# A change to a kernel

A Trainium2 kernel in raw Bass. Each change is traced through the code before it is run; then its result is given, and at the end why.

## The inputs

From the reference program:

~~~python
D_MODEL = 1024
BATCH = 1
SEQ = 128
DEPTH = 2
DEC_BATCH = 1
DEC_SEQ = 128
PAST_LEN = 128
GRID_W = 64
HEAD_DIM = 64
ROPE_THETA = 10000.0
ROPE_FREQS = HEAD_DIM // 4
Q_BLOCK = 128
RMS_EPS = 1e-6
N_EVEN = (DEPTH + 1) // 2
N_ODD = DEPTH // 2
A_Q_HEADS = 8
A_KV_HEADS = 2
A_GROUP = A_Q_HEADS // A_KV_HEADS
B_HEADS = 4
B_V_DIM = 2 * HEAD_DIM
A_Q_W = A_Q_HEADS * HEAD_DIM
A_KV_W = A_KV_HEADS * HEAD_DIM
B_QK_W = B_HEADS * 2 * HEAD_DIM
B_V_W = B_HEADS * B_V_DIM
AB_IN = A_Q_W + 2 * A_KV_W + 2 * B_QK_W + B_V_W
AB_OUT = A_Q_W + B_V_W
AB_SPLITS = (A_Q_W, A_Q_W + A_KV_W, A_Q_W + 2 * A_KV_W, A_Q_W + 2 * A_KV_W + B_QK_W,
             A_Q_W + 2 * A_KV_W + 2 * B_QK_W)
C_HEADS = 16
C_WIDTH = C_HEADS * HEAD_DIM
NA_ROWS = 8
NA_COLS = 16
N_EXPERTS = 16
N_GROUPS = 4
EXPERTS_PER_GROUP = N_EXPERTS // N_GROUPS
TOP_K = 2
D_EXPERT = 1024
kernel_name = 'hybrid_diffusion_prefix_step'
F32 = jnp.float32
~~~

The reference program's inputs, by name, type and shape:

~~~text
x_prompt: float32 [1, 128, 1024]
x_sample: float32 [1, 128, 1024]
cache_a_k: float32 [1, 1, 128, 2, 64]
cache_a_v: float32 [1, 1, 128, 2, 64]
cache_b_k: float32 [1, 1, 128, 4, 2, 64]
cache_b_v: float32 [1, 1, 128, 4, 128]
cache_c_k: float32 [1, 1, 128, 16, 64]
cache_c_v: float32 [1, 1, 128, 16, 64]
c: float32 [1, 1024]
c_ctx: float32 [1024]
w_mod: float32 [2, 1024, 6144]
b_mod: float32 [2, 6144]
norm_mix: float32 [2, 1024]
norm_ffn: float32 [2, 1024]
w_in_ab: float32 [1, 1024, 2304]
w_out_ab: float32 [1, 1024, 1024]
a_q_norm: float32 [1, 64]
a_k_norm: float32 [1, 64]
b_q_norm: float32 [1, 64]
b_k_norm: float32 [1, 64]
lam_q1: float32 [1, 64]
lam_k1: float32 [1, 64]
lam_q2: float32 [1, 64]
lam_k2: float32 [1, 64]
b_subln: float32 [1, 128]
w_in_c: float32 [1, 1024, 3072]
w_out_c: float32 [1, 1024, 1024]
c_q_norm: float32 [1, 64]
c_k_norm: float32 [1, 64]
c_rpb: float32 [1, 16, 15, 31]
w_router: float32 [1024, 16]
b_router: float32 [16]
w_gate: float32 [2, 16, 1024, 1024]
w_up: float32 [2, 16, 1024, 1024]
w_down: float32 [2, 16, 1024, 1024]
~~~

## The kernel

This version passes the check below. Parts that the changes do not touch are left out, as marked.

~~~python
import numpy as np
import concourse.bass as bass
from concourse import mybir
from contextlib import ExitStack
F32 = mybir.dt.float32
I32 = mybir.dt.int32
ALU = mybir.AluOpType
ACT = mybir.ActivationFunctionType
AX = mybir.AxisListType
D = 1024
P = 128
DC = D // P
TT = 2
LAYERS = 2
HD = 64
# ... lines 16 to 25 left out
UC = 512
SLOTS = 6
# ... lines 28 to 30 left out
MOE_UNITS = 12
GC = 4 * UC
AHEAD = 4
OUTSIDE = AHEAD + 2
# ... lines 35 to 47 left out
        at, n = CONST[name]
# ... lines 49 to 66 left out
    for half, pos in enumerate((np.arange(P) // GRID_W, np.arange(P) % GRID_W)):
# ... lines 68 to 117 left out
def banks_of(l, item):
# ... lines 119 to 127 left out
    if kind == "hT":
        return [("hT", l) + rest + (h,) for h in range(2)]
# ... lines 130 to 138 left out
EMPTIED_BY = {"vecT": "dve", "bT": "dve", "modT": "dve", "T": "act", "S": "act", "PT": "act",
              "O": "dve", "oT": "act", "gb": "act", "wo": "dve", "hk": "act", "rt": "act", "pos": "dve"}
def pt_jobs(l, t, b):
    return 2 if t == 1 and (l == 1 or b < 2) else 1
def squared_cols(l, u):
    return max(0, min(UC, SQUARED[l] - u * UC))
def psum_jobs():
    names = [("vecT",), ("bT",)]
    for l in range(LAYERS):
# ... lines 148 to 156 stand in the diff
        for j in range(2):
            add(*[("S",) + turn(l, j) + (e,) for e in range(2)])
        add(*FILL[l]["scores"])
        for j in range(TURNS):
            t, b = turn(l, j)
            add(*[("PT", t, b, k) for k in range(pt_jobs(l, t, b))])
            if j + 2 < TURNS:
                add(*[("S",) + turn(l, j + 2) + (e,) for e in range(2)])
            add(*FILL[l].get((j,), []))
            add(("O", t, b))
            add(*FILL[l][j])
        names.append(None)
    def engine(name):
        kind = name[0]
        if kind == "hT":
            return ("act", "dve")[name[4]]
        if kind == "qkv":
# ... lines 174 to 177 left out
def build(nc, a):
    ctx = ExitStack()
    with ctx:
        def sb(name, shape, dt=F32):
            return ctx.enter_context(nc.sbuf_tensor(name, shape, dt))
        def sem(name):
            return ctx.enter_context(nc.semaphore(name))
        ring = [sb(f"ring{i}", [P, DC, UC]) for i in range(SLOTS)]
        flat = [r[:, :, :].rearrange("p c n -> p (c n)") for r in ring]
# ... lines 187 to 189 left out
        hT = sb("hT", [P, DC, TT * P])
# ... lines 191 to 228 left out
        bank = [ctx.enter_context(nc.psum_tensor(f"bank{i}", [P, 512], F32)) for i in range(8)]
        sums_bank = bank[0]
        def K(name):
            at, n = CONST[name]
            return const[:, at:at + n]
        lamv = early[:, 0:256].rearrange("p (i d) -> p i d", i=4)
        lamw = early[:, 256:384].rearrange("p (i d) -> p i d", i=2)
        subg = early[:, 384:512]
        qkv = [work[:, 3072 * t:3072 * (t + 1)] for t in range(TT)]
# ... lines 238 to 259 left out
        hT_flat = hT[:, :, :].rearrange("p c n -> p (c n)")
        hgT = hT_flat[:, 0:1024].rearrange("p (c s) -> p c s", c=8)
        hidT = hT_flat[:, 1024:2048].rearrange("p (c s) -> p c s", c=8)
# ... lines 263 to 265 left out
        def htok(t):
            return work[:, 12288 - D * t:13312 - D * t]
        pick = work[:, 13312:13568].rearrange("p (t s) -> p t s", t=2)
        gpick = work[:, 13568:13824].rearrange("p (t s) -> p t s", t=2)
        GT = work[:, 13824:14080].rearrange("p (t q) -> p t q", t=2)
        filled = sem("bank_filled")
        emptied = {"act": sem("bank_emptied_act"), "dve": sem("bank_emptied_dve")}
        last_mod = [sem(f"last_first_mod_loaded{r}") for r in range(2)]
# ... lines 274 to 280 stand in the diff
        ld_x = [sem(f"ld_x{t}") for t in range(TT)]
        ld_cache = [sem(f"ld_cache{l}") for l in range(LAYERS)]
        ld_bias = sem("ld_bias")
        turns = sem("turns")
        out_kv = [sem(f"out_kv{l}") for l in range(LAYERS)]
        out_y = sem("out_y")
        cleared = sem("cleared")
        sig_ready, cond_ready, lam_dot, lam_exp, lam_ready = (
            sem(n) for n in ("sig_ready", "cond_ready", "lam_dot", "lam_exp", "lam_ready"))
        mod_used, mod_emptied, mod_ready, gates_taken = (
            sem(n) for n in ("mod_used", "mod_emptied", "mod_ready", "gates_taken"))
        half_squares = sem("half_squares")
        power_asked, power_taken = sem("power_asked"), sem("power_taken")
        ssq_ready, xn_ready, x_ready = sem("ssq_ready"), sem("xn_ready"), sem("x_ready")
        copied, squares, normed, bias_masked = sem("qkv_copied"), sem("squares"), sem("qk_normed"), sem("bias_masked")
        max_ready, shared, o_ready = (sem(n) for n in ("max_ready", "probs_shared", "o_ready"))
        logit_max, mask_ready, rounds_ready = (sem(n) for n in ("logit_max", "mask_ready", "rounds_ready"))
        dve_step = sem("dve_step")
        M = [{n: sem(f"{n}{l}") for n in (
            "up_done", "picked", "gathered", "hg_ready", "sig_done", "hid_done", "scattered", "y_added",
            "gates_spread", "gates_ready", "kept_loaded0", "kept_loaded1", "gates_picked", "gt_done", "gt_ready", "ht_done", "ht_ready", "yd0_ready", "yd1_ready", "gate_half", "up_half", "down_half", "gate_taken")} for l in range(LAYERS)]
        powers = {}
        for l in range(LAYERS):
            n = SQUARED[l] // HD
            powers["norm", l, 0, 1], powers["norm", l, 0, 0] = ss[:, 1:2], ss[:, 0:1]
            powers["qk", l, 1], powers["qk", l, 0] = hss[:, 32:32 + n], hss[:, 0:n]
            if l == 0:
                powers["sub", 0, 1], powers["sub", 0, 0] = hss[:, 32:36], hss[:, 32:36]
            powers["norm", l, 1, 1], powers["norm", l, 1, 0] = ss[:, 1:2], ss[:, 0:1]
        jobs = [j for j in psum_jobs() if j]
        number = {name: k for k, (name, _) in enumerate(jobs)}
        engine_of = dict(jobs)
        done_at, seen = {}, {"act": 0, "dve": 0}
# ... lines 314 to 319 stand in the diff
                after_loop.update(range(k, k + 7))
            else:
                k += 1
        units = dense_units(0) + dense_units(1)
        N0 = len(dense_units(0))
        unit_no = {u: i for i, u in enumerate(units)}
        def dense_slot(g):
            return (g if g < N0 else g - OUTSIDE) % SLOTS
        MOE_AT = [N0 % SLOTS, dense_slot(len(units))]
        projected = [("qkv", l, u, t) for l in range(LAYERS)
                     for name, _ in jobs if name[0:2] == ("qkv", l) for u, t in [name[2:]] if squared_cols(l, u)]
        def ring_turn(n, k):
            if n == 0:
                return k if k < SLOTS else None if k < SLOTS + AHEAD else k - AHEAD
            return MOE_UNITS - AHEAD + k if k < 4 else None if k < 6 else MOE_UNITS - OUTSIDE + k
        def used(n, k):
            if isinstance(n, int):
                return SLOTS + OUTSIDE + ring_turn(n, k) + 1
            return n * MOE_UNITS + (SLOTS + k + 1)
        def fill(name):
            return number[name] + 1
        def squares_of(name):
            return projected.index(name) + 1
        def read_at(g):
            if units[g][0] == "mod":
                l, group, k = units[g][1:]
# ... lines 346 to 357 left out
        def unit_src(u):
            kind, l, i = u
            w = {"in": w_in[l], "out": w_out[l]}[kind]
            order = "(c p) n -> p c n" if kind == "out" else "(p c) n -> p c n"
# ... lines 362 to 368 left out
        def _(sp):
            def load(g):
                u, slot = units[g], dense_slot(g)
                if u[0] == "mod":
                    l, group, k = u[1:]
                    src = a["w_mod"][l].rearrange("(p r) n -> p r n", r=8)[:, 2 * k:2 * k + 2, GC * group:GC * (group + 1)]
                    sp.dma_start(rows2[slot][:, :, :], src).then_inc(dense_ld[slot], 16)
                else:
                    sp.dma_start(ring[slot][:, :, 0:unit_cols(u)], unit_src(u)).then_inc(dense_ld[slot], 16)
            def experts(l):
                def load(k, at, to, loaded):
                    w, half = [(a["w_gate"], 0), (a["w_gate"], 1), (a["w_up"], 0), (a["w_up"], 1),
                               (a["w_down"], 0), (a["w_down"], 1)][k // 2]
                    flat_w = w[l].rearrange("e k n -> (e k n)")[bass.ds(at, D * D)]
                    order = "(h p r) -> h p r" if k >= 8 else "(p h r) -> h p r"
                    sp.dma_start(to, flat_w.rearrange(order, h=2, p=P)[half]).then_inc(loaded, 16)
                def load_in_turn(k, at, wait):
                    slot = (MOE_AT[l] - OUTSIDE + k) % SLOTS
                    sp.wait_ge(moe_used[l], wait)
                    sp.sem_inc(turns, 1)
                    load(k, at, flat[slot], moe_ld[l][slot])
                def load_early(n, k):
                    o = ring_turn(n, k)
                    slot = (MOE_AT[l] + o) % SLOTS
                    sp.wait_ge(moe_used[l], OUTSIDE + o + 1)
                    load(k, (2 * n + k % 2) * D * D, flat[slot], moe_ld[l][slot])
                def units_of(n, i):
                    at = [sp.snap(i * (2 * D * D) + e * D * D) for e in range(2)]
                    for k in range(MOE_UNITS):
# ... lines 398 to 419 stand in the diff
                    load(k, (k % 2) * D * D, flat[slot], moe_ld[l][slot])
                def load_ahead(e):
                    load(SLOTS + e, e * D * D, ahead[e].rearrange("p c n -> p (c n)"), ahead_ld[l][e])
                def load_kept(e, c, j=None):
                    src = a["w_down"][l].rearrange("e k n -> (e k n)")[e * D * D:(e + 1) * D * D].rearrange("(h p r) -> h p r", h=2, p=P)[0]
                    for half in (0, 1) if j is None else (j,):
                        at = D * c + UC * half
                        sp.dma_start(kept_rows(e, c, half), src[:, at:at + UC]).then_inc(M[l][f"kept_loaded{e}"], 16)
# ... lines 428 to 431 left out
                sp.wait_ge(filled, fill(("S", l) + turn(l, TURNS - 1) + (1,)))
                load_ahead(0)
                load_kept(0, 3)
                sp.wait_ge(filled, fill(("wo", l, 1, 1)))
# ... lines 436 to 438 left out
                if l == 0:
                    sp.wait_ge(filled, fill(("oT", 0, 0)))
                load_kept(1, 3, 0)
                sp.wait_ge(filled, fill(last_value))
# ... lines 443 to 445 left out
                for k in range(free, SLOTS):
                    load_first(k)
                    if k == free + 1:
                        sp.wait_ge(filled, fill(("wo", l, 1, 0)))
# ... lines 450 to 452 left out
                sp.wait_ge(filled, fill(("hT", l, 1, 0, 1)))
                load_kept(1, 2)
                sp.wait_ge(gates_taken, 2 * l + 2)
                sp.wait_ge(filled, fill(("modT", 1, 2 * l)))
# ... lines 457 to 477 left out
            for g in range(N0):
                if g >= SLOTS:
                    sp.wait_ge(*read_at(g - SLOTS))
                if g == 3:
                    sp.dma_start(x[:, 1, :], a["x_sample"][0]).then_inc(ld_x[1], 16)
                    for r in range(2):
                        src = a["w_mod"][0].rearrange("(p r) n -> p r n", r=8)[:, 6 + r, 0:GC]
                        sp.dma_start(rows2[g][:, r, :], src).then_inc(last_mod[r], 16)
                    continue
# ... lines 487 to 493 stand in the diff
                if g < N0 + SLOTS:
                    sp.wait_ge(moe_used[0], more * (PAIRS * MOE_UNITS) + (PAIRS * MOE_UNITS + g - N0 + 1))
                else:
                    sp.wait_ge(*read_at(g - SLOTS))
                load(g)
            experts(1)
            for t, name in ((1, "y_sample"), (0, "y_prompt")):
                for u in range(2):
                    cols = slice(u * UC, (u + 1) * UC)
                    sp.wait_ge(x_ready, 4 * 3 + 2 * (1 - t) + u + 1)
                    sp.dma_start(a[name][:, cols], x[:, t, cols]).then_inc(out_y, 16)
            sp.wait_ge(out_y, 64)
        @block.gpsimd
        def _(pool):
            pool.memset(cond[:, :, :], 0.0).then_inc(cleared, 1)
            pool.memset(gates[:, :, :], 0.0).then_inc(cleared, 1)
            def power(*which):
                v = powers[which]
                pool.wait_ge(power_asked, list(powers).index(which) + 1)
                pool.tensor_tensor(v, v, K("mhalf")[:, 0:v.shape[1]], ALU.pow).then_inc(power_taken, 1)
# ... lines 514 to 532 stand in the diff
                        at, row = (2 + 3 * kind) * D + u * UC, 32 * (2 * kind + u) + 2
                        pool.dma_start(gates[row:row + 1, l, :], a["b_mod"][l:l + 1, at:at + UC]).then_inc(ld_gb, 16)
            pool.dma_start(wr[:, :, :], a["w_router"].rearrange("(p c) e -> p c e", p=P)).then_inc(ld_router, 16)
            pool.dma_start(br[:, :], a["b_router"].partition_broadcast(P)).then_inc(ld_router, 16)
            for l in range(LAYERS):
                if l == 1:
                    power("norm", 1, 0, 1)
                    power("norm", 1, 0, 0)
                    pool.wait_ge(filled, fill(("qkv", 1, 1, 1)))
# ... lines 542 to 544 left out
                    for r in range(2):
                        for r2 in range(2):
                            src = bass.AP(rpb.tensor, rpb.offset + (r2 - r + 7) * 31 + 15 - 63, [[1, 64], [15 * 31, 16], [1, 64]])
                            pool.dma_start(bias[64 * r:64 * r + 64, :, 64 * r2:64 * r2 + 64], src).then_inc(ld_bias, 16)
                power("qk", l, 1)
                power("qk", l, 0)
                pool.wait_ge(normed, 2 * l + 2)
                pool.wait_ge(*emptied_by(("qkv", l, IN_UNITS[l] - 1, 0)))
# ... lines 553 to 556 left out
                for name, at, n in outs:
                    pool.dma_start(a[name], qkv[0][:, at:at + n]).then_inc(out_kv[l], 16)
# ... lines 559 to 566 left out
        def _(pe):
            order = iter(range(len(jobs)))
            def bank_free(name):
                k = number[name]
                assert k == next(order), name
# ... lines 572 to 574 left out
            def arrived(u):
                g = unit_no[u]
                slot = dense_slot(g)
                pe.wait_ge(dense_ld[slot], 16 * len([h for h in range(g + 1) if dense_slot(h) == slot and h != 3]))
                return slot
            def transposes(name, parts):
                b = bank_free(name)
                for i, src in enumerate(parts):
                    ins = pe.transpose(b[:, i * P:(i + 1) * P], src, K("ident"))
                ins.then_inc(filled, 1)
            def mod(l, group, k):
                halves = (l, group, k) == (0, 0, 3)
                w = rows2[3 if halves else arrived(("mod", l, group, k))]
                if k == 0 and 3 * l + group:
# ... lines 589 to 594 stand in the diff
                        if 2 * group + j // 2 in (2, 5):
                            out, cols = sums_bank[rows, :], cols[:, UC * j:UC * (j + 1)]
                        else:
                            out = sums_bank[rows, :].rearrange("m (p c) -> m p c", c=4)
                            cols = cols[:, D * (j // 2):D * (j // 2 + 1)].rearrange("p (q c) -> p q c", c=8)[:, :, 4 * (j % 2):4 * (j % 2) + 4]
                        ins = pe.matmul(out, cond[:, 2 * k + r, :], cols, start=(k, r) == (0, 0), stop=(k, r) == (3, 1),
                                        tile_position=(0, 32 * j))
# ... lines 602 to 607 stand in the diff
                ins.then_inc(filled, 1)
            def norm(l, kind, t):
# ... lines 610 to 618 stand in the diff
                b = bank_free(("qkv", l, u, t))
                for h in range(2):
                    pe.wait_ge(*emptied_by(("hT", l, 0, t, h)))
                for c in range(DC):
                    ins = pe.matmul(b[:, 0:n], hT[:, c, t * P:(t + 1) * P], w[:, c, 0:n], start=c == 0, stop=c == DC - 1)
                ins.then_inc(filled, 1)
            def gate_rows(l, u, t):
# ... lines 626 to 628 left out
                pe.wait_ge(gates_taken, 2 * l + 1 + (number["modT", l, 2] < number["gb", l, u, t]))
                pe.matmul(b[:, :], K("selg")[:, i:i + 1].to_broadcast([P, P]), gates[:, l, :], start=True, stop=True).then_inc(filled, 1)
            def out_project(l, u, t):
# ... lines 632 to 638 left out
                ins.then_inc(filled, 1)
# ... lines 640 to 659 left out
            def scores(l, j):
# ... lines 661 to 669 left out
                banks = [bank_free(("S", l, t, b, e)) for e in range(2)]
                for i in range(2):
                    for e in range(2):
# ... lines 673 to 677 left out
                        if i == 1 and not biased:
                            ins.then_inc(filled, 1)
                    for e in range(2) if biased else ():
                        ins = pe.matmul(banks[e][:, i * nk + P:(i + 1) * nk], K("rev8"), bias[:, 4 * b + 2 * i + e, :],
                                        start=False, stop=True)
                        if i == 1:
                            ins.then_inc(filled, 1)
# ... lines 685 to 692 left out
            def values(l, j):
# ... lines 694 to 698 left out
                if j % BATCHES == 0:
                    pe.wait_ge(*emptied_by(("qkv", l, IN_UNITS[l] - 1, t)))
# ... lines 701 to 722 left out
                ins.then_inc(filled, 1)
            def logits(l, t):
                for h in range(2):
                    pe.wait_ge(*emptied_by(("hT", l, 1, t, h)))
# ... lines 727 to 730 left out
                ins.then_inc(filled, 1)
                for h in range(2):
                    transposes(("hk", l, t, h), [hT[:, 4 * h + i, t * P:(t + 1) * P] for i in range(4)])
            def positions(l):
# ... lines 735 to 744 left out
                pe.matmul(b[:, 32:48], K("ones"), chosen[:, 1, :], start=False, stop=True).then_inc(filled, 1)
# ... lines 746 to 769 left out
            def experts(l):
# ... lines 771 to 788 left out
                def product(n, k, banks, lhs, ready, half_done=None):
                    early = isinstance(n, int)
                    turn_of = ring_turn(n, k) if early else k - OUTSIDE
                    kept = turn_of is None
                    apart = kept and (n, k) == (0, SLOTS + 2)
                    slots = [0, 0] if kept else [(MOE_AT[l] + turn_of + e) % SLOTS for e in range(2)]
                    h = k // 2 % 2
                    for e in range(2):
                        if apart:
                            pe.wait_ge(m[f"kept_loaded{e}"], 128)
                        elif kept:
                            pe.wait_ge(ahead_ld[l][e], 16 * (n + 1))
                        else:
                            pe.wait_ge(moe_ld[l][slots[e]], (0 if early else 32 * n) + 16 * (1 + turn_of // SLOTS))
                    def weights(e, c, j):
                        if apart:
                            return kept_rows(e, c, j)
                        return (ahead[e] if kept else rows4[slots[e]])[:, c, j * UC:(j + 1) * UC]
                    pe.wait_ge(ready, 2 * n + 1 + h)
                    for j in range(2):
                        if (k, j) == (0, 1):
                            pe.wait_ge(ready, 2 * n + 2)
                        for c in range(4):
                            for e in range(2):
                                ins = pe.matmul(bank[banks[j]][64 * e:64 * e + 64, :], lhs[:, 4 * h + c, 64 * e:64 * e + 64],
                                                weights(e, c, j),
                                                start=(h, c) == (0, 0), stop=(h, c) == (1, 3), tile_position=(0, 64 * e))
                                if (j, c) == (1, 3) and not kept:
                                    ins.then_inc(moe_used[l], 1)
                        if early and (n, k, j) == (0, SLOTS, 1):
# ... lines 819 to 839 stand in the diff
                        i = 4 + 2 * u + t
                        pe.matmul(bank[4 + 2 * t + u][:, :], K("selg")[:, i:i + 1].to_broadcast([P, P]), gates[:, l, :],
                                  start=True, stop=True).then_inc(m["gates_spread"], 1)
                def last_scatter(n):
                    for t in (1, 0):
                        for h in range(2):
                            if t == 1:
                                pe.wait_ge(m[f"yd{h}_ready"], n)
                            pe.matmul(bank[4 + 2 * t + h][:, :], GT[:, t, :], yd[:, h * UC:(h + 1) * UC],
                                      start=True, stop=True).then_inc(m["scattered"], 1)
                def hidden_transposed(n, h):
                    pe.wait_ge(m["hid_done"], 2 * n + h + 1)
                    for c in range(4):
                        ins = pe.transpose(bank[4 + h][:, c * P:(c + 1) * P], quarter(hid, h, c), K("ident"))
                    ins.then_inc(m["ht_done"], 1)
                last = number["pos", l]
                before, behind = ([jobs[k][0] for k in range(last - 6, last + 1) if (bank_of(jobs[k][0]) is bank[1]) == first] for first in (True, False))
# ... lines 857 to 860 left out
                pe.sem_inc(moe_used[l], SLOTS + OUTSIDE)
                def pair(n, final=False):
                    product(n, 0, (0, 1), hgT, m["hg_ready"])
# ... lines 864 to 866 left out
                    for t in range(TT):
                        ins = pe.transpose(bank[3][:, t * P:(t + 1) * P], gpick[:, t, :], K("ident"))
                    ins.then_inc(m["gt_done"], 1)
                    product(n, 2, (0, 1), hgT, m["hg_ready"], m["gate_half"])
                    pe.wait_ge(m["gt_ready"], n + 1)
                    if final:
                        pe.wait_ge(m["y_added"], 4 * n + 4)
                        expert_gate_rows(1)
                    product(n, 4, (2, 3), hgT, m["hg_ready"])
# ... lines 876 to 885 stand in the diff
                    if not final:
                        gather(n + 1)
# ... lines 888 to 894 stand in the diff
                if AHEAD > 2:
                    keep_busy(8)
                gather(0, first=True)
                for name in behind:
                    pe.wait_ge(*emptied_by(name))
                pair(0)
                pair(1)
# ... lines 902 to 905 left out
                pair(more * PAIRS + (PAIRS - 1), final=True)
# ... lines 907 to 910 left out
            for name, rows in ((("vecT",), vecs), (("bT",), bvec)):
                n, b = rows.shape[0], bank_free(name)
                for c in range(DC):
                    ins = pe.transpose(b[:, c * n:(c + 1) * n], channels(rows, c), K("ident")[0:n, 0:n])
                ins.then_inc(filled, 1)
            pe.wait_ge(cond_ready, 1)
            for k in range(4):
                mod(0, 0, k)
            for l in range(LAYERS):
                if l == 1:
                    mod(1, 1, 0)
# ... lines 922 to 928 stand in the diff
                    project(l, u, 1)
                attention(l)
                more = experts(l)
        @block.scalar
        def _(act):
            for row, src in ((0, a["c_ctx"]), (1, a["c"]), (2, a["norm_mix"]), (4, a["norm_ffn"])):
                n = 2 if row >= 2 else 1
                src = src.rearrange("(r p) -> r p", p=D) if len(src.shape) == 1 else src
                act.dma_start(vecs[row:row + n, :], src).then_inc(ld_vec, 16)
            act.dma_start(bvec, a["b_mod"].rearrange("l (r p) -> (l r) p", p=D)).then_inc(ld_vec, 16)
            act.dma_start(const[:, 0:NFIRST], a["tables"][:, 0:NFIRST]).then_inc(ld_first, 16)
            def mod(l, group):
                g = 3 * l + group
                act.wait_ge(mod_used, 4 * g + 4)
                if g:
                    act.wait_ge(filled, fill(("modT",) + divmod(g - 1, 3)))
                    act.wait_ge(gates_taken, 2 * l + max(group - 1, 0))
                act.activation(m4[:, :], sums_bank[:, :], ACT.Copy).then_inc(mod_emptied, 1)
            def norm(l, kind, t):
                done = 4 * (2 * l + kind)
                if (kind, t) == (1, 0):
                    for u in range(2):
                        act.wait_ge(x_ready, done - 1 + u)
                        act.activation(xn(1, 0)[:, u * UC:(u + 1) * UC], x[:, 0, u * UC:(u + 1) * UC], ACT.Square,
                                       accum_out=ss[:, 3 * u:3 * u + 1]).then_inc(half_squares if u == 0 else ssq_ready, 1)
                    return
                act.wait_ge(*((ld_x[t], 16) if done == 0 else (x_ready, done - 2 * t)))
                act.activation(xn(kind, t), x[:, t, :], ACT.Square, accum_out=ss[:, t:t + 1]).then_inc(ssq_ready, 1)
            def modulate(l, kind, t):
                act.wait_ge(mod_ready, 2 * l + kind + 1)
                name = ("hT", l, kind, t, 0)
                act.wait_ge(filled, fill(name))
# ... lines 961 to 964 left out
            def router(l, t):
# ... lines 966 to 970 left out
                for h in range(2):
                    name = ("hk", l, t, h)
                    act.wait_ge(filled, fill(name))
                    act.activation(htok(t)[:, h * UC:(h + 1) * UC], bank_of(name)[:, :], ACT.Copy).then_inc(emptied["act"], 1)
            def project(l, u, t):
                name, n, m = ("qkv", l, u, t), unit_cols(("in", l, u)), squared_cols(l, u)
                b = bank_of(name)
                act.wait_ge(filled, fill(name))
                ins = act.activation(qkv[t][:, u * UC:u * UC + n], b[:, 0:n], ACT.Copy)
                if m:
                    ins.then_inc(copied, 1)
                    act.wait_ge(copied, squares_of(name))
                    act.activation(b[:, 0:m], b[:, 0:m], ACT.Square).then_inc(squares, 1)
                else:
                    ins.then_inc(emptied["act"], 1)
            def heads_transposed(l, t):
                own = P * t
                for i in range(2 + K_JOBS[l, t]):
                    name = ("T", l, t, i)
                    act.wait_ge(filled, fill(name))
                    src = bank_of(name)[:, :].rearrange("p (c q) -> p c q", c=4)
# ... lines 992 to 1006 left out
                    act.activation(dst, src, ACT.Copy).then_inc(emptied["act"], 1)
            def exps(l, j):
# ... lines 1009 to 1011 left out
                if j >= 2:
                    pt, pb = turn(l, j - 2)
                    act.wait_ge(filled, fill(("PT", l, pt, pb, pt_jobs(l, pt, pb) - 1)))
# ... lines 1015 to 1020 left out
            def probs_transposed(l, j):
# ... lines 1022 to 1024 left out
                for k in range(pt_jobs(l, t, b)):
                    name = ("PT", l, t, b, k)
                    act.wait_ge(filled, fill(name))
# ... lines 1028 to 1030 left out
            def outputs_transposed(l, t):
                act.wait_ge(filled, fill(("oT", 0, t)))
                act.activation(oT(0, t, 4, 4), bank_of(("oT", 0, t))[:, :], ACT.Copy).then_inc(emptied["act"], 1)
            def spread_gate(l, u, t):
                name = ("gb", l, u, t)
                act.wait_ge(filled, fill(name))
# ... lines 1037 to 1063 left out
            def experts(l):
                m = M[l]
                def gathered(n):
                    for h in range(2):
                        act.wait_ge(m["gathered"], 2 * n + h + 1)
                        act.activation(hgT[:, 4 * h:4 * h + 4, :], bank[h][:, :].rearrange("p (c s) -> p c s", c=4),
                                       ACT.Copy).then_inc(m["hg_ready"], 1)
                def hidden_transposed(n, h):
                    act.wait_ge(m["ht_done"], 2 * n + h + 1)
                    act.activation(hidT[:, 4 * h:4 * h + 4, :], bank[4 + h][:, :].rearrange("p (c s) -> p c s", c=4),
                                   ACT.Copy).then_inc(m["ht_ready"], 1)
                def sigmoid(n, h):
                    if h == 0:
                        act.wait_ge(m["gate_half"], n + 1)
                    else:
                        act.wait_ge(moe_used[l], used(n, 3))
                    act.activation(sg[:, h * UC:(h + 1) * UC], bank[h][:, :], ACT.Sigmoid).then_inc(m["sig_done"], 1)
                def pair(n, final=False):
# ... lines 1082 to 1086 left out
                    if final:
                        for i, (t, u) in enumerate(((1, 0), (1, 1), (0, 0), (0, 1))):
                            act.wait_ge(m["gates_spread"], i + 1)
                            act.activation(gbuf[:, 2 * t + u, :], bank[4 + 2 * t + u][:, :], ACT.Copy).then_inc(m["gates_ready"], 1)
# ... lines 1091 to 1094 left out
                    act.wait_ge(moe_used[l], used(n, 11))
                    act.activation(yd[:, UC:2 * UC], bank[7][:, :], ACT.Copy).then_inc(m["yd1_ready"], 1)
# ... lines 1097 to 1135 left out
        def _(dve):
# ... lines 1137 to 1141 left out
            def ask(which, n):
                v = powers[which]
                dve.tensor_scalar(v, v, 1.0 / n, EPS, ALU.mult, ALU.add).then_inc(power_asked, 1)
            def taken(which):
                dve.wait_ge(power_taken, list(powers).index(which) + 1)
            def mod(l, group):
                name = ("modT", l, group)
                dve.wait_ge(filled, fill(name))
# ... lines 1150 to 1163 left out
                if group != 1:
                    dve.wait_ge(*emptied_by(name))
                    dst, g0 = modc[:, l, 1 if group == 0 else 3, :, :], 16 + 8 * group + 8 * l
                    dve.scalar_tensor_tensor(out=dst, in0=dst, scalar=1.0, in1=vT[:, g0:g0 + 8].unsqueeze(1).to_broadcast([P, TT, DC]),
                                             op0=ALU.add, op1=ALU.mult).then_inc(mod_ready, 1)
            def norm_asked(l, kind, t):
                if (kind, t) == (1, 0):
# ... lines 1171 to 1173 left out
                    dve.scalar_tensor_tensor(out=ss[:, 0:1], in0=ss[:, 3:4], scalar=1.0 / D, in1=ss[:, 2:3], op0=ALU.mult, op1=ALU.add).then_inc(power_asked, 1)
# ... lines 1175 to 1180 left out
            def modulate(l, kind, t):
                dve.wait_ge(mod_ready, 2 * l + kind + 1)
                name = ("hT", l, kind, t, 1)
                dve.wait_ge(filled, fill(name))
# ... lines 1185 to 1189 left out
            def largest_logit(l, t):
                name = ("rt", l, t)
                dve.wait_ge(filled, fill(name))
                then(dve.tensor_reduce(st2[:, t:t + 1], bank_of(name)[:, 0:NE], AX.X, ALU.max))
                dve.tensor_scalar(st2[:, t:t + 1], st2[:, t:t + 1], -1.0, None, ALU.mult).then_inc(logit_max, 1)
            def project(l, u, t):
                name, n, m = ("qkv", l, u, t), unit_cols(("in", l, u)), squared_cols(l, u)
                if m:
                    dve.wait_ge(squares, squares_of(name))
                    at = 32 * t + u * (UC // HD)
                    dve.tensor_reduce(hss[:, at:at + m // HD], bank_of(name)[:, 0:m].rearrange("p (h d) -> p h d", d=HD),
                                      AX.X, ALU.add).then_inc(emptied["dve"], 1)
                elif t == 1:
                    dve.wait_ge(filled, fill(name))
                    dve.tensor_copy(qkv[1][:, u * UC:u * UC + n], bank_of(name)[:, 0:n]).then_inc(emptied["dve"], 1)
            def heads_of(t, lo, n):
                return qkv[t][:, lo:lo + n * HD].rearrange("p (h d) -> p h d", d=HD)
            def qk_asked(l, t):
                dve.wait_ge(*emptied_by(("qkv", l, 3, t)))
                ask(("qk", l, t), HD)
# ... lines 1210 to 1223 left out
            def rotate():
# ... lines 1225 to 1236 left out
                for lo, n in ROPED:
                    cols = slice(lo, lo + n * HD)
                    ins = dve.tensor_tensor(qkv[1][:, cols], qkv[1][:, cols], rot[:, cols], ALU.add)
                ins.then_inc(normed, 1)
            def mask_bias():
                dve.wait_ge(ld_const, 16)
                dve.wait_ge(ld_bias, 64)
                dve.tensor_tensor(bias, bias, K("negrev").unsqueeze(1).to_broadcast([P, 16, P]), ALU.add).then_inc(bias_masked, 1)
            def maxima(l, j):
# ... lines 1246 to 1249 left out
                for e in range(2):
                    name = ("S", l, t, b, e)
                    dve.wait_ge(filled, fill(name))
# ... lines 1253 to 1273 left out
            def outputs(l, j):
                t, b = turn(l, j)
                name = ("O", l, t, b)
                dve.wait_ge(filled, fill(name))
# ... lines 1278 to 1287 left out
            def sub_norm(t):
# ... lines 1289 to 1291 left out
                dve.tensor_tensor(v, v, subg[:, :].unsqueeze(1).to_broadcast([P, 4, 2 * HD]), ALU.mult).then_inc(o_ready, 1)
            def out_project(l, u, t):
                name, k, cols = ("wo", l, u, t), 2 * t + u, slice(u * UC, (u + 1) * UC)
                dve.wait_ge(*emptied_by(("gb", l, u, t)))
                dve.wait_ge(filled, fill(name))
                dve.tensor_tensor(tmp[:, k % 2, :], bank_of(name)[:, :], gbuf[:, k, :], ALU.mult).then_inc(emptied["dve"], 1)
                dve.wait_ge(*emptied_by(name))
                dve.tensor_tensor(x[:, t, cols], x[:, t, cols], tmp[:, k % 2, :], ALU.add).then_inc(x_ready, 1)
# ... lines 1300 to 1344 left out
            def router(l):
                flat = lambda v: v[:, :, :].rearrange("p t e -> p (t e)")
# ... lines 1347 to 1375 left out
                dve.wait_ge(filled, fill(name))
# ... lines 1377 to 1386 left out
                    ins = dve.tensor_tensor(table(slot_t, t), by_rounds(slot_of[:, t, :]), K("before").rearrange("p (r e) -> p r e", e=NE), ALU.add)
# ... lines 1388 to 1393 left out
            def experts(l):
# ... lines 1395 to 1413 left out
                def gated(n, h):
                    dve.wait_ge(m["sig_done"], 2 * n + h + 1)
                    half = slice(h * UC, (h + 1) * UC)
                    dve.tensor_tensor(hid[:, half], sg[:, half], bank[h][:, :], ALU.mult).then_inc(m["gate_taken"], 1)
                def hidden(n, h):
                    dve.wait_ge(m["gate_taken"], 2 * n + h + 1)
                    half = slice(h * UC, (h + 1) * UC)
                    if h == 0:
                        dve.wait_ge(m["up_half"], n + 1)
                    elif isinstance(n, int) and n == 0:
                        dve.wait_ge(m["up_done"], 1)
                    else:
                        dve.wait_ge(moe_used[l], used(n, 7))
                    dve.tensor_tensor(hid[:, half], hid[:, half], bank[2 + h][:, :], ALU.mult).then_inc(m["hid_done"], 1)
                def add_scattered(n):
                    for h in range(2):
                        for t in (1, 0):
                            dve.wait_ge(m["scattered"], 4 * n + (2 * h + 2 - t))
                            cols = slice(h * UC, (h + 1) * UC)
                            dve.tensor_tensor(y[:, t, cols], y[:, t, cols], bank[4 + 2 * t + h][:, :], ALU.add).then_inc(m["y_added"], 1)
                def add_earlier(n):
                    dve.wait_ge(m["y_added"], 4 * n + 4)
                    dve.wait_ge(m["gates_ready"], 4)
                    for u in range(2):
                        for t in range(TT):
                            cols = slice(u * UC, (u + 1) * UC)
# ... lines 1440 to 1442 left out
                def add_last(n, u, t):
                    count, cols = 2 * (1 - t) + u + 1, slice(u * UC, (u + 1) * UC)
                    dve.wait_ge(m["scattered"], 4 * n + count)
                    dve.tensor_tensor(tmp[:, u, :], bank[4 + 2 * t + u][:, :], gbuf[:, 2 * t + u, :], ALU.mult).then_inc(m["y_added"], 1)
                    dve.wait_ge(m["y_added"], 4 * n + count)
                    dve.tensor_tensor(x[:, t, cols], x[:, t, cols], tmp[:, u, :], ALU.add).then_inc(x_ready, 1)
                def pair(n, final=False):
# ... lines 1450 to 1460 left out
                    dve.wait_ge(m["down_half"], n + 1)
                    dve.tensor_copy(yd[:, 0:UC], bank[6][:, :]).then_inc(m["yd0_ready"], 1)
# ... lines 1463 to 1486 left out
            for name, dst in ((("vecT",), vT), (("bT",), bT)):
                dve.wait_ge(filled, fill(name))
# ... lines 1489 to 1494 left out
            for l in range(LAYERS):
                if l == 0:
                    norm_asked(0, 0, 1)
                    normed_rows(0, 0, 1)
                    mod(0, 0)
                modulate(l, 0, 1)
                if l == 0:
                    norm_asked(0, 0, 0)
# ... lines 1503 to 1516 stand in the diff
                    dve.wait_ge(lam_exp, 1)
                    then(dve.tensor_tensor(lam[:, 0:1], lam[:, 3:4], lam[:, 2:3], ALU.subtract))
                    then(dve.tensor_scalar(lam[:, 0:1], lam[:, 0:1], -LAM_INIT, None, ALU.add))
                attention(l)
                modulate(l, 1, 1)
                out_project(l, 0, 0)
                if l == 0:
# ... lines 1524 to 1541 left out
def kernel(**inputs):
# ... lines 1543 to 1552 left out
    for name, shape in _OUTS:
        flat = nc.dram_tensor("out_" + name, (P, int(np.prod(shape)) // P), F32, kind="ExternalOutput").ap()
# ... lines 1555 to 1558 left out
~~~

## The check

Each version is built for the chip and then run in the instruction-level simulator with its race detector on. The run must end, and the outputs must be finite and agree with the reference within bounds. A version can fail by a data race, a semaphore race, a deadlock, NaN or inf, wrong values, a read of memory that it has not written, or a refusal by the build. The simulator fills memory that was never written with NaN and refuses most reads of bytes that still belong to an earlier tile. The race detector takes semaphore waits and drains, with what follows from them, as order. Queue order serves between TensorE's matmuls and transposes, except in the row-tile case below; on another engine it does not order a compute instruction's write after an earlier compute instruction's read, whatever the distance. It also counts as data races, when nothing orders them, two engines on one PSUM bank and 32-partition quadrant, reads included; two matmuls from different row tiles of one tiling mode into one bank and quadrant; and two Pool instructions in which different Q7 cores both read or both write the same 16 partitions, the cores being counted from each operand's start partition. A wait on an engine's compute instruction covers its earlier compute instructions. Most reads of SBUF or PSUM bytes last written under another tensor's name are refused, padding included.

## Change 1, to the kernel above

~~~diff
--- before.py
+++ after.py
@@ -148,9 +148,10 @@
         def add(*items):
             for item in items:
                 names.extend(banks_of(l, item))
+        add(("hT", 0, 1))
         if l == 0:
             add(("modT", 0))
-        add(("hT", 0, 1), ("in", 0, 1), ("hT", 0, 0), ("in", 1, 1), ("in", 2, 1), ("in", 3, 1))
+        add( ("in", 0, 1), ("hT", 0, 0), ("in", 1, 1), ("in", 2, 1), ("in", 3, 1))
         add(*FILL[l]["head"])
         add(("T", 1))
         add(*FILL[l]["keys"])
@@ -274,7 +275,7 @@
         dense_ld = [sem(f"dense_loaded{i}") for i in range(SLOTS)]
         moe_used = [sem(f"moe_used{l}") for l in range(LAYERS)]
         moe_ld = [[sem(f"moe_loaded{l}_{i}") for i in range(SLOTS)] for l in range(LAYERS)]
-        last_ld = [[sem(f"last_loaded{l}_{h}") for h in range(4)] for l in range(LAYERS)]
+        last_ld = [[sem(f"last_loaded{l}_{h}") for h in range(2)] for l in range(LAYERS)]
         ahead_ld = [[sem(f"ahead_loaded{l}_{e}") for e in range(2)] for l in range(LAYERS)]
         ld_first, ld_const, ld_vec, ld_gb, ld_small, ld_router = (
             sem(n) for n in ("ld_first_const", "ld_const", "ld_vec", "ld_gate_bias", "ld_small", "ld_router"))
@@ -314,6 +315,8 @@
         for name, eng in jobs:
             seen[eng] += 1
             done_at[name] = seen[eng]
+        one, other = ("modT", 0, 0), ("hT", 0, 0, 1, 1)
+        done_at[one], done_at[other] = done_at[other], done_at[one]
         after_loop, k = set(), 0
         for j in psum_jobs():
             if j is None:
@@ -398,22 +401,17 @@
                         load_in_turn(k, at[k % 2], n * MOE_UNITS + (k + 1))
                 def last_units(n):
                     at = [(2 * (PAIRS - 1) + e) * D * D for e in range(2)]
-                    for k in range(MOE_UNITS):
-                        if k in (6, 7, 10, 11):
-                            continue
+                    for k in range(MOE_UNITS - 2):
                         load_in_turn(k, at[k % 2], n * MOE_UNITS + (k + 1))
-                        if k == 5:
-                            in_halves(n, 6, at, a["w_up"], "(p h r) -> h p r")
-                    in_halves(n, 10, at, a["w_down"], "(h p r) -> h p r")
-                def in_halves(n, k, at, w, order):
                     for half in range(2):
                         for e in range(2):
-                            slot = (MOE_AT[l] - OUTSIDE + k + e) % SLOTS
-                            src = w[l].rearrange("e k n -> (e k n)")[at[e]:at[e] + D * D].rearrange(order, h=2, p=P)[1]
+                            k = MOE_UNITS - 2 + e
+                            slot = (MOE_AT[l] - OUTSIDE + k) % SLOTS
+                            src = a["w_down"][l].rearrange("e k n -> (e k n)")[at[e]:at[e] + D * D].rearrange("(h p r) -> h p r", h=2, p=P)[1]
                             if half == 0:
-                                sp.wait_ge(moe_used[l], n * MOE_UNITS + (k + e + 1))
+                                sp.wait_ge(moe_used[l], n * MOE_UNITS + (k + 1))
                             cols = slice(2 * D * half, 2 * D * (half + 1))
-                            sp.dma_start(flat[slot][:, cols], src[:, cols]).then_inc(last_ld[l][(k - 6) // 2 + half], 16)
+                            sp.dma_start(flat[slot][:, cols], src[:, cols]).then_inc(last_ld[l][half], 16)
                 def load_first(k):
                     slot = (MOE_AT[l] + k) % SLOTS
                     sp.wait_ge(*read_at((N0 if l == 0 else len(units)) - SLOTS + k))
@@ -487,7 +485,7 @@
                 load(g)
                 if g == 4:
                     sp.dma_start(x[:, 0, :], a["x_prompt"][0]).then_inc(ld_x[0], 16)
-                if g == SLOTS - 1:
+                if g == SLOTS + 1:
                     sp.dma_start(const[:, NFIRST:], a["tables"][:, NFIRST:]).then_inc(ld_const, 16)
             more = experts(0)
             for g in range(N0, len(units)):
@@ -514,19 +512,19 @@
             pool.wait_ge(ld_first, 16)
             power("norm", 0, 0, 1)
             pool.wait_ge(cleared, 2)
-            pool.wait_ge(last_mod[0], 16)
+            power("norm", 0, 0, 0)
+            pool.wait_ge(filled, fill(("qkv", 0, 1, 1)))
             for i, name in enumerate(("a_q_norm", "a_k_norm", "b_q_norm", "b_k_norm", "c_q_norm", "c_k_norm")):
                 pool.dma_start(gain[:, i, :], a[name][0].partition_broadcast(P)).then_inc(ld_small, 16)
-            pool.dma_start(subg[:, :], a["b_subln"][0].partition_broadcast(P)).then_inc(ld_small, 16)
-            for i, name in enumerate(("lam_q1", "lam_k1", "lam_q2", "lam_k2")):
-                pool.dma_start(lamv[:, i, :], a[name][0].partition_broadcast(P)).then_inc(ld_small, 16)
-            power("norm", 0, 0, 0)
             at = 0
             for name in ("cache_a_k", "cache_a_v", "cache_b_k", "cache_b_v"):
                 src = a[name][0, 0]
                 src = src.rearrange("k h s d -> k (h s d)") if len(src.shape) == 4 else src.rearrange("k h d -> k (h d)")
                 pool.dma_start(cache[:, at:at + src.shape[1]], src).then_inc(ld_cache[0], 16)
                 at += src.shape[1]
+            pool.dma_start(subg[:, :], a["b_subln"][0].partition_broadcast(P)).then_inc(ld_small, 16)
+            for i, name in enumerate(("lam_q1", "lam_k1", "lam_q2", "lam_k2")):
+                pool.dma_start(lamv[:, i, :], a[name][0].partition_broadcast(P)).then_inc(ld_small, 16)
             for l in range(LAYERS):
                 for kind in range(2):
                     for u in range(2):
@@ -589,6 +587,9 @@
                     pe.wait_ge(mod_emptied, 3 * l + group)
                 for r in range(2):
                     if halves:
+                        if r == 1:
+                            norm(0, 0, 1)
+                            keep_busy(3, bank[7])
                         pe.wait_ge(last_mod[r], 16)
                     for j in range(4):
                         rows, cols = slice(32 * j, 32 * j + 32), w[:, r, :]
@@ -602,6 +603,8 @@
                 ins.then_inc(mod_used, 1)
             def mod_transposed(l, group):
                 pe.wait_ge(mod_emptied, 3 * l + group + 1)
+                if (l, group) == (0, 0):
+                    keep_busy(1)
                 b = bank_free(("modT", l, group))
                 for c in range(4):
                     ins = pe.transpose(b[:, c * P:(c + 1) * P], m4.rearrange("r (p c) -> r c p", c=4)[:, c, :], K("ident"))
@@ -610,9 +613,9 @@
                 pe.wait_ge(xn_ready, 4 * l + 2 * kind + 2 - t)
                 for h in range(2):
                     transposes(("hT", l, kind, t, h), [channels(xn(kind, t), 4 * h + i) for i in range(4)])
-            def keep_busy(times):
+            def keep_busy(times, where=sums_bank):
                 for _ in range(times):
-                    pe.matmul(sums_bank[:, 0:P], K("ident"), K("ident"), start=True, stop=True)
+                    pe.matmul(where[:, 0:P], K("ident"), K("ident"), start=True, stop=True)
             def project(l, u, t):
                 w = ring[arrived(("in", l, u))]
                 n = unit_cols(("in", l, u))
@@ -819,21 +822,22 @@
                             ins.then_inc(m["up_done"], 1)
                         if half_done and j == 0:
                             ins.then_inc(half_done, 1)
-                def product_by_rows(n, k, banks, lhs, ready, half_done):
+                def last_product(n):
+                    k = MOE_UNITS - 2
                     slots = [(MOE_AT[l] - OUTSIDE + k + e) % SLOTS for e in range(2)]
-                    pe.wait_ge(ready, 2 * n + 2)
+                    pe.wait_ge(m["ht_ready"], 2 * n + 2)
                     for half in range(2):
-                        pe.wait_ge(last_ld[l][(k - 6) // 2 + half], 32)
+                        pe.wait_ge(last_ld[l][half], 32)
                         for j in range(2):
                             for c in range(2 * half, 2 * half + 2):
                                 for e in range(2):
-                                    ins = pe.matmul(bank[banks[j]][64 * e:64 * e + 64, :], lhs[:, 4 + c, 64 * e:64 * e + 64],
+                                    ins = pe.matmul(bank[6 + j][64 * e:64 * e + 64, :], hidT[:, 4 + c, 64 * e:64 * e + 64],
                                                     rows4[slots[e]][:, c, j * UC:(j + 1) * UC],
                                                     start=False, stop=c == 3, tile_position=(0, 64 * e))
                                     if (j, c) == (1, 3):
                                         ins.then_inc(moe_used[l], 1)
                             if (half, j) == (1, 0):
-                                ins.then_inc(half_done, 1)
+                                ins.then_inc(m["down_half"], 1)
                 def expert_gate_rows(t):
                     pe.wait_ge(gates_taken, 2 * l + 2)
                     for u in range(2):
@@ -876,10 +880,7 @@
                     if final:
                         expert_gate_rows(0)
                         pe.wait_ge(m["gates_ready"], 4)
-                    if final:
-                        product_by_rows(n, 6, (2, 3), hgT, m["hg_ready"], m["up_half"])
-                    else:
-                        product(n, 6, (2, 3), hgT, m["hg_ready"], m["up_half"])
+                    product(n, 6, (2, 3), hgT, m["hg_ready"], m["up_half"])
                     if not (isinstance(n, int) and n == 0):
                         pe.wait_ge(m["y_added"], 4 * n + 4)
                     hidden_transposed(n, 0)
@@ -888,7 +889,7 @@
                     hidden_transposed(n, 1)
                     product(n, 8, (6, 7), hidT, m["ht_ready"])
                     if final:
-                        product_by_rows(n, 10, (6, 7), hidT, m["ht_ready"], m["down_half"])
+                        last_product(n)
                     else:
                         product(n, 10, (6, 7), hidT, m["ht_ready"], m["down_half"])
                 pe.sem_inc(m["scattered"], 4)
@@ -922,7 +923,8 @@
                     pe.wait_ge(M[0]["y_added"], more * (4 * PAIRS) + (4 * PAIRS + 4))
                 else:
                     mod_transposed(0, 0)
-                norm(l, 0, 1)
+                if l == 1:
+                    norm(1, 0, 1)
                 project(l, 0, 1)
                 norm(l, 0, 0)
                 for u in range(1, 4):
@@ -1503,14 +1505,14 @@
                     normed_rows(0, 0, 0)
                 project(l, 0, 1)
                 modulate(l, 0, 0)
+                for u in range(1, 4):
+                    project(l, u, 1)
+                qk_asked(l, 1)
                 if l == 0:
                     dve.wait_ge(ld_small, 16 * 11)
                     then(dve.tensor_tensor(lamw[:, :, :], lamv[:, 0:4:2, :], lamv[:, 1:4:2, :], ALU.mult))
                     dve.tensor_reduce(lam[:, 0:2], lamw[:, :, :], AX.X, ALU.add).then_inc(lam_dot, 1)
                     then(dve.tensor_scalar(subg[:, :], subg[:, :], 1.0 - LAM_INIT, None, ALU.mult))
-                for u in range(1, 4):
-                    project(l, u, 1)
-                qk_asked(l, 1)
                 qk_norm(l, 1)
                 if l == 0:
                     rotate()
~~~

### Trace

1. The diff, hunk by hunk.
- psum_jobs: ("hT",0,1) now precedes ("modT",0) at l=0; job numbers, `filled` counts, bank rotation.
- `last_ld`: 2 semaphores per layer.
- `done_at` of modT(0,0) and hT(0,0,1,1) swapped; `emptied["dve"]`.
- SP `last_units`: units 6, 7 load through `load_in_turn`; only 10, 11 in halves; `moe_used`, `moe_ld`, `turns`, `last_ld`.
- Late `const` load moves from g=5 to g=7; `ld_const`.
- Pool: drops the `last_mod[0]` wait, takes power(norm,0,0,0) first, waits for fill of qkv(0,1,1), reorders the small loads; `gain`, `cache`, `subg`, `lamv`, `ld_small`.
- PE `mod`: `norm(0,0,1)` and `keep_busy(3, bank[7])` before r=1 of k=3.
- `mod_transposed`: `keep_busy(1)` into `sums_bank`.
- `keep_busy` gains `where`.
- `last_product` replaces `product_by_rows`; final unit 6 uses `product`.
- PE main: `norm(l,0,1)` only for l=1.
- DVE: lambda block moves behind `qk_asked(l,1)`.

2. Job numbers at l=0: vecT 0, bT 1, hT(0,0,1,0) 2, hT(0,0,1,1) 3, modT(0,0) 4, qkv(0,0,1) 5, hT(0,0,0,0/1) 6, 7, qkv(0,1,1) 8. PE calls `bank_free` in the order vecT, bT, the two hT jobs (inside mod(0,0,3)), modT, qkv. That meets `assert k == next(order)`. At l=1 the list is as before and `norm(1,0,1)` stays in place. In the PE function, `norm` and `keep_busy` are defined after `mod` but before the call `mod(0, 0, k)`, so the names resolve.

3. Do the DVE counts match the swap? In job order the DVE counts are vecT 1, bT 2, hT(0,0,1,1) 3, modT 4 (hT h=0 belongs to "act"). DVE runs `mod(0, 0)` before `modulate(l, 0, 1)`, so modT's increment is the third and hT's the fourth. The swap gives modT 3 and hT 4, which agrees. `dve.wait_ge(*emptied_by(name))` in `mod` asks for 3 and gets its own increment. `project(0,0,1)` on PE waits for 4. The number of increments in lines 1150 to 1163 is left out.

4. Can the early norm deadlock? PE waits `xn_ready >= 4*0+0+2-1 = 1`. DVE gives that in `normed_rows(0,0,1)`, before `mod(0,0)`. The chain is `ld_x[1]` (SP at g=3, no wait for g<6), ACT Square, `power_asked`, then Pool `power("norm",0,0,1)`. None of it needs `mod_used` 4, provided ACT runs norm(0,0,1) before mod(0,0). ACT's main order is left out. DVE's printed order puts the norm before the mod. `xn` is read earlier than before, under the same wait.

5. Banks. Lines 572 to 574 and `bank_of` are left out. `sums_bank = bank[0]` stands apart, and `after_loop.update(range(k, k + 7))` with `range(last - 6, last + 1)` counts seven jobs, consistent with seven rotating banks. `bank_of(jobs[k][0]) is bank[1]` shows bank 1 among them. With bank 1 + k%7, jobs 0 to 4 take banks 1 to 5 and bank 7 first goes to job 6. With any rotation of seven, jobs 0 to 6 hold distinct banks. Only an assignment that puts job 0 or 1 on bank 7 would put `keep_busy(3, bank[7])` on the bank of the DVE reads of vecT or bT, and these reads come before the `xn_ready` increment that PE has waited for. Jobs 2 and 3 are written just before it, so bank 7 there would overwrite columns 0:128 of hT. No printed line shows such an assignment. A later PE job on bank 7 follows in queue order, and its readers wait on `filled`.

6. Does the inserted work break the sums group? The group in bank 0 starts at (k,r)=(0,0) and stops at (3,1). The Trainium skill, "PSUM — Partial Sum Buffer", states that a first matmul clears the written-bits only of its own bank, on the quadrants it writes. The transposes and the `keep_busy` matmuls go to other banks, so bank 0 keeps its bits and r=1 accumulates. All of these contract from partition 0, so no second row tile is involved.

7. `keep_busy(1)` writes `sums_bank[:, 0:P]`. ACT reads the bank in `act.activation(m4[:, :], sums_bank[:, :], ACT.Copy).then_inc(mod_emptied, 1)`. The write follows `pe.wait_ge(mod_emptied, 3 * l + group + 1)`, value 1, so the read is complete. The next group opens with `start=True` on each quadrant j. ACT's next read waits `mod_used >= 8`, an increment on a later matmul. `K("ident")` is already read by the vecT transposes.

8. SP at g=7 first waits `read_at(1)`: unit 1 is a mod(0,0) unit, read before any attention. If the `in` units follow the four mod units, g=6 waits on unit 0 and g=7 on unit 1, both met by `mod_used`. `ld_const` still ends at 16, and `dve.wait_ge(ld_const, 16)` is unchanged. A reader of late constants that blocks mod(0,0,1) would already have had to wait; none is printed.

9. Pool order. power(norm,0,0,0) waits `power_asked >= 2`, from `norm_asked(0,0,0)` after `modulate(0,0,1)`, which needs no Pool load. `filled >= 9` needs `project(0,1,1)` on PE: hT jobs 6 and 7 emptied, by ACT and by DVE `modulate(0,0,0)`. In the old DVE order the wait `ld_small >= 176` came after `modulate(0,0,0)`. It now comes after `qk_asked(0,1)`, which needs qkv(0,3,1) emptied. On ACT, a wait for `lam_dot` placed before project(0,1..3,1) would close a cycle with `qk_asked`. That order is left out. `ld_small` still totals 6+1+4 = 11 DMAs, 176, and the wait precedes `qk_norm`, so `gain` is covered. The `ld_gb` loads now follow job 8; modT group 0 holds mod parts 0 and 1, not gates 2 or 5. The removed `last_mod[0]` wait guarded a ring slot that these DMAs do not touch. `cleared >= 2` still precedes the `gates` DMAs. Power order on Pool stays index 1, 2, then qk at 3, 4. Whether `early` or `cache` alias other buffers is left out; these loads only move later and their readers wait on the load semaphores.

10. Final pair, SP against PE. With slot (A - 6 + k) % 6, units 0 to 5 fill each slot once, 6 to 9 refill slots A..A+3, and 10, 11 use A+4, A+5 through `last_ld`. `product(n, 6, ...)` waits `moe_ld >= 32n + 16*(1 + 0//6) = 32n + 16`. For k=0 the same slots wait `32n + 16*(1 + (-6)//6) = 32n`. Unit 6 now adds the 16, so the wait is met exactly. Unit 8 waits 32n+16 on slots A+2, A+3, as before. Each load waits `moe_used >= 12n + k + 1`; with the initial 12 and 8 increments for the two early pairs plus the offsets of `used`, this formula is the one the loop pairs use, and for k=6 it releases after unit 0's matmuls. `moe_used` gains 2 in `product(6)` at (j,c)=(1,3), and `up_half` gains 1 at j=0; `used(n,7)` is reached as in other pairs.

11. `last_product`: each `last_ld[l][half]` gets two DMAs, 32, and PE waits for the full 32. Half 0 loads columns 0:2048, rows c=0,1 of `rows4`; half 1 loads c=2,3. Banks 6, 7, `hidT`, `ht_ready >= 2n+2` and `down_half` equal the old arguments. `turns` gains two more increments per layer; no wait on it is printed.

12. DVE neighbours. `ask(("qk",0,1))` writes `hss`; the moved block writes `lamw`, `lam`, `subg`. `taken` is inside `qk_norm`, after it. `lam_exp` is still awaited after `lam_dot` rises. No new operand type appears.

13. Weighing. No printed line yields a fault. The riskiest new accesses are `keep_busy(1)` into bank 0, closed by the `mod_emptied` wait, and `keep_busy(3, bank[7])`, which rests on the unprinted bank assignment. ACT's unprinted order around `lam_dot` leaves a smaller chance of deadlock. The forecast is a pass.

Verdict before the run: it passes the check (chance of passing: 77 in 100).

### Result

The version passed the check. It also gave the right result on a Trainium2 chip.

## Why change 1 passed

A near version deadlocked:

~~~text
DeadlockException: Deadlock detected!
simulate(): machine quiescent with 7 timeline(s) still parked — deadlock:
  Core 0: DVE waits for an instruction of its own.
  The program has branches, so an instruction said to be still to come may never run.
  Core 0: DVE is stuck at I-4514 (TensorScalarPtr, kernel.py:1167): bank_emptied_dve (Sem102) is 3 and must be >= 4. DVE I-4520 (TensorScalarPtr, kernel.py:1186) would add 1, but comes 5 instructions after this wait, on the same engine; 57 more instructions would add to it.
[cut]
~~~

From that version to this one:

~~~diff
--- before.py
+++ after.py
@@ -316,4 +316,6 @@
             seen[eng] += 1
             done_at[name] = seen[eng]
+        one, other = ("modT", 0, 0), ("hT", 0, 0, 1, 1)
+        done_at[one], done_at[other] = done_at[other], done_at[one]
         after_loop, k = set(), 0
         for j in psum_jobs():
~~~

The change moves ("hT", 0, 1) ahead of ("modT", 0) in the job list, because PE now runs `norm(0, 0, 1)` inside `mod(0, 0, 3)`. DVE keeps its old order: `mod(0, 0)` comes before `modulate(l, 0, 1)`. `done_at` counts the increments of `bank_emptied_dve` in job order: vecT 1, bT 2, hT(0,0,1,1) 3, modT(0,0) 4. DVE makes them in program order, with modT third and hT fourth. The rule comes from the code: a wait value that is to cover an increment must be at least the increment's place in the order of the engine that makes it, and no engine may wait for a value that only its own later instruction supplies. The line `done_at[one], done_at[other] = done_at[other], done_at[one]` restores this, giving modT 3 and hT 4.

The near version lacks the swap. Its message shows DVE stuck at I-4514 with `bank_emptied_dve` at 3 and a wait for 4. This is `dve.wait_ge(*emptied_by(name))` in DVE's `mod`, ahead of the `scalar_tensor_tensor` into `modc`. The next increment, I-4520, stands 5 instructions later on the same engine, at line 1186, inside DVE's `modulate`, whose first call `modulate(0, 0, 1)` follows `mod(0, 0)`, so it can never run.

`keep_busy(1)` writes `sums_bank` only after `pe.wait_ge(mod_emptied, 3 * l + group + 1)`, so ACT's copy of that bank is complete. The chip run gave the right result.

The trace in hindsight. Step 3 decided it; its counts 3 and 4 match the near version's message.

Step 9 is false in "hT jobs 6 and 7 emptied": `project(0, 1, 1)` on PE has t = 1, so `pe.wait_ge(*emptied_by(("hT", l, 0, t, h)))` names jobs 2 and 3; jobs 6 and 7 only come before it in PE's order. Step 9 is loose in "The removed `last_mod[0]` wait guarded a ring slot": that semaphore marks the arrival of row 0 of `rows2[3]`, and on Pool it held back the small DMAs and the instructions behind them. Step 10 is false in "8 increments for the two early pairs": pair 0 gives 8 (12 units, 4 kept) and pair 1 gives 10 (2 kept), 18 in all.

Step 5 rested on the left-out bank assignment, steps 4 and 9 on ACT's left-out order. The pass settles both for the check: no conflict on bank 7 and no cycle through `lam_dot`.

To carry over. When a job moves in a shared list from which semaphore wait values are counted, recount the increments in the program order of each engine that makes them, and check that no engine waits for a value that only its own later instruction supplies.
